# A change to a kernel

A Trainium2 kernel in raw Bass. Each change is traced through the code before it is run; then its result is given, and at the end why.

## The inputs

From the reference program:

~~~python
D_MODEL = 1024
BATCH = 1
SEQ = 512
DEPTH = 1
CHUNK = 64
MIX_WIDTH = D_MODEL
GM_WIDTH = MIX_WIDTH // 2
GM_BLOCK = 128
GM_GROUPS = 4
GM_CH = GM_WIDTH // GM_GROUPS
MLA_HEADS = 8
QK_NOPE = 64
QK_ROPE = 32
QK_DIM = QK_NOPE + QK_ROPE
V_DIM = 64
MLA_WIDTH = MLA_HEADS * V_DIM
Q_LORA = 384
KV_LORA = 256
ROPE_THETA = 10000.0
Q_BLOCK = 128
IN_COLS = 2 * GM_WIDTH + Q_LORA + KV_LORA + QK_ROPE
N_EXPERTS = 64
TOP_K = 8
N_GROUPS = 8
TOPK_GROUPS = 4
EXPERT_FF = 256
SHARED_FF = 256
ROUTED_SCALE = 2.5
EXPERT_BLOCK = 8
EPS = 1e-6
kernel_name = "hybrid_gmlp_mla_moe_adaln_trunk"
_drawn_inputs = setup_inputs
def setup_inputs(seed: int = 0) -> dict:
    key = jax.random.key(seed)
    ks = jax.random.split(key, 32)
    L, D = DEPTH, D_MODEL
    def nrm(k, shape, scale):
        return jax.random.normal(k, shape, dtype=jnp.float32) * scale
    def gain(k, shape):
        return 1.0 + 0.02 * jax.random.normal(k, shape, dtype=jnp.float32)
    offset = jax.random.randint(ks[2], (BATCH, 1), 0, 256, dtype=jnp.int32) * CHUNK
    positions = offset + jnp.arange(SEQ, dtype=jnp.int32)[None, :]
    return {
        "x": nrm(ks[0], (BATCH, SEQ, D), 1.0),
        "c": nrm(ks[1], (BATCH, D), 1.0),
        "positions": positions,
        "norm_mix_g": gain(ks[3], (L, D)),
        "norm_ffn_g": gain(ks[4], (L, D)),
        "w_ada": nrm(ks[5], (L, D, 6 * D), 0.5 * D ** -0.5),
        "b_ada": nrm(ks[6], (L, 6 * D), 0.02),
        "w_in": nrm(ks[7], (L, D, IN_COLS), D ** -0.5),
        "gm_ln_g": gain(ks[8], (L, GM_GROUPS, GM_CH)),
        "gm_ln_b": nrm(ks[9], (L, GM_GROUPS, GM_CH), 0.02),
        "gm_ws": nrm(ks[10], (L, GM_GROUPS, GM_BLOCK, GM_BLOCK), GM_BLOCK ** -0.5),
        "gm_bs": gain(ks[11], (L, GM_GROUPS, GM_BLOCK)),
        "q_a_g": gain(ks[12], (L, Q_LORA)),
        "w_q_up": nrm(ks[13], (L, Q_LORA, MLA_HEADS * QK_DIM), Q_LORA ** -0.5),
        "kv_a_g": gain(ks[14], (L, KV_LORA)),
        "w_kv_up": nrm(ks[15], (L, KV_LORA, MLA_HEADS * (QK_NOPE + V_DIM)), KV_LORA ** -0.5),
        "q_norm_g": gain(ks[16], (L, QK_DIM)),
        "k_norm_g": gain(ks[17], (L, QK_DIM)),
        "out_norm_g": gain(ks[18], (L, MIX_WIDTH)),
        "w_out": nrm(ks[19], (L, MIX_WIDTH, D), MIX_WIDTH ** -0.5),
        "w_router": nrm(ks[20], (L, D, N_EXPERTS), D ** -0.5),
        "router_bias": nrm(ks[21], (L, N_EXPERTS), 0.01),
        "w_exp_gate": nrm(ks[22], (L, N_EXPERTS, D, EXPERT_FF), D ** -0.5),
        "w_exp_up": nrm(ks[23], (L, N_EXPERTS, D, EXPERT_FF), D ** -0.5),
        "w_exp_down": nrm(ks[24], (L, N_EXPERTS, EXPERT_FF, D), EXPERT_FF ** -0.5),
        "w_sh_gate": nrm(ks[25], (L, D, SHARED_FF), D ** -0.5),
        "w_sh_up": nrm(ks[26], (L, D, SHARED_FF), D ** -0.5),
        "w_sh_down": nrm(ks[27], (L, SHARED_FF, D), SHARED_FF ** -0.5),
    }
def setup_inputs(seed=0):
    import zlib
    import numpy as np
    out = dict(_drawn_inputs(seed))
    spreads = {}
    factors = {'norm_mix_g': 4.232,
     'gm_ln_g': 27.906,
     'gm_ln_b': 32.392,
     'gm_bs': 23.117,
     'q_a_g': 8.0,
     'kv_a_g': 4.703,
     'q_norm_g': 5.923,
     'k_norm_g': 8.0,
     'out_norm_g': 3.948,
     'norm_ffn_g': 2.926}
    for name, (base, spread) in spreads.items():
        noise = np.random.default_rng([zlib.crc32(name.encode()), seed]).standard_normal(out[name].shape)
        drawn = base * np.exp(spread * noise) if base else spread * noise
        out[name] = __import__('jax').numpy.asarray(drawn.astype(out[name].dtype))
    for name, factor in factors.items():
        out[name] = (out[name] * factor).astype(out[name].dtype)
    return out
~~~

## The kernel

This version passes the check below. Parts that the changes do not touch are left out, as marked.

~~~python
from contextlib import ExitStack
import numpy as np
import concourse.bass as bass
from concourse import mybir
F32 = mybir.dt.float32
F32R = mybir.dt.float32r
I32 = mybir.dt.int32
ALU = mybir.AluOpType
ACT = mybir.ActivationFunctionType
AX = mybir.AxisListType
P = 128
KB = 1024
# ... lines 13 to 25 left out
def trunk_kernel(nc, a, out):
    S, D = a["x"].shape[1:]
    T = S // P
    C = D // P
    GW = a["gm_ln_g"].shape[1] * a["gm_ln_g"].shape[2]
    GG, GB = a["gm_ws"].shape[1:3]
    QL, KL = a["q_a_g"].shape[1], a["kv_a_g"].shape[1]
    QC, KC = QL // P, KL // P
    QD = a["q_norm_g"].shape[1]
    H = a["w_q_up"].shape[2] // QD
    KVD = a["w_kv_up"].shape[2] // H
    VD = (D - GW) // H
    NOPE = KVD - VD
    ROPE = QD - NOPE
    RH = ROPE // 2
    IN = a["w_in"].shape[2]
    LAT = IN - 2 * GW
    NE, _, FF = a["w_exp_gate"].shape[1:]
    FC = FF // P
    EG = NE // N_GROUPS
    BANK = 512
    ADA = a["w_ada"].shape[2] // BANK
    ADA_FIRST = 4
    HK = C // 2
    MAXX = 32
    NSMALL = 9
    scale = float(QD) ** -0.5
# ... lines 53 to 55 left out
    with ExitStack() as ctx:
# ... lines 57 to 59 left out
        def at(name, kb, shape, dt=F32):
            return nc.alloc_sbuf_tensor_at(name, shape, dt, offset=base + int(kb * KB))
        def sem(name):
            return ctx.enter_context(nc.semaphore(name))
        bank = [ctx.enter_context(nc.psum_tensor(f"bank{i}", [P, BANK], F32)) for i in range(8)]
        x = at("x_sb", 0, [P, T, D])
        mod = at("mod_rows", 16, [P, 6, D])
        GATE1, SH2, G2, GATE2 = 2, 3, 4, 5
        w_u = at("w_u_sb", 40, [P, C, GW])
        w_v = at("w_v_sb", 56, [P, C, GW])
        w_lat = at("w_lat_sb", 72, [P, C, LAT])
        ada_w = [at(f"ada_w{i}", kb, [P, C, BANK]) for i, kb in enumerate((94, 110, 40))]
        h = at("h_sb", 126, [P, T, D])
        hT = at("hT", 143, [P, C, S])
        first_w = [at(f"first_w{i}", kb, [P, HK, D]) for i, kb in enumerate((94, 110, 167, 40))]
# ... lines 75 to 89 stand in the diff
        w_q_high = at("w_q_high", 80, [P, QC, H * QD], F32R)
        w_q_low = at("w_q_low", 126, [P, QC, H * QD], F32R)
        w_kv_high = [at(f"w_kv_high{i}", kb, [P, H * KVD], F32R) for i, kb in enumerate((159, 89))]
        w_kv_low = at("w_kv_low", 135, [P, KC, H * KVD], F32R)
        latT_high = at("latT_high", 56, [P, QC + KC, S], F32R)
# ... lines 95 to 115 stand in the diff
        sco = at("sco", 151, [P, T, NE])
        bia = at("bia", 152, [P, T, NE])
# ... lines 118 to 130 left out
        runs = at("runs", 133, [P, 3 * NE])
# ... lines 132 to 135 left out
        HC = C // 2
# ... lines 137 to 164 left out
        def small(name, shape, dt=F32):
# ... lines 166 to 169 left out
        ident = small("ident", [P, P])
# ... lines 171 to 175 left out
        part = small("part", [P, 1])
        backward = small("backward", [P, T])
        epsc = small("epsc", [P, 1])
# ... lines 179 to 183 left out
        lnst = small("lnst", [P, T * GG, 6])
        lnmv = small("lnmv", [P, T * GG, 2])
        latss = small("latss", [P, T, 2])
        qkss = small("qkss", [P, 2, T, H])
        oss = small("oss", [P, T, 2])
        xeT_high.append(at("xeT_high1", place[0], [P, C, P], F32R))
        xeT_low.append(at("xeT_low1", place[0] + 4, [P, C, P], F32R))
        ln_g = small("ln_g", [P, GW])
        ln_b = small("ln_b", [P, GW])
        ws_raw = small("ws_raw", [P, GG, GB])
        lsq = at("lsq", 18, [P, QL])
        ws_low = small("ws_low", [P, GG, GB])
        bsT = small("bsT", [P, GG])
        qa_g = small("qa_g", [P, QC])
        kva_g = small("kva_g", [P, KC])
        qn_g = small("qn_g", [P, QD])
        kn_g = small("kn_g", [P, QD])
        on_g = small("on_g", [P, C])
# ... lines 202 to 206 left out
        cos = small("cos", [P, T, RH])
        sin = small("sin", [P, T, RH])
# ... lines 209 to 221 left out
        ld = {n: sem("ld_" + n) for n in ("x", "c", "pos", "gmix", "gffn", "small", "ws", "wlat", "wv", "wu", "wq", "wr", "wsh", "wsd")}
# ... lines 223 to 225 left out
        (consts, dve_step, pool_step, silu_c, rs_ok, col_ok, col_mm, ada_dve, acc_ok, ada_mm, mod_ok, gains_ok,
         ss_ok, std_ok, h_ok, hT_tr, hT_raw, hT_ok, wsT_tr, wsT_ok, proj_mm, proj_ok) = (sem(n) for n in (
            "consts", "dve_step", "pool_step", "silu_c", "rs_ok", "col_ok", "col_mm", "ada_dve", "acc_ok", "ada_mm",
            "mod_ok", "gains_ok", "ss_ok", "std_ok", "h_ok", "hT_tr", "hT_raw", "hT_ok", "wsT_tr", "wsT_ok", "proj_mm", "proj_ok"))
        (stats_ok, vstats_ok, vstd_ok, lstd_ok, lrstd_ok, latn_ok, latT_tr, latT_ok, v_ok, gate_mm, gate_ok, kpe_ok, up_mm, up_ok, sq_ok,
# ... lines 231 to 240 stand in the diff
            "flip_set", "key_ok", "key_tr", "found_ok", "found_tr", "foundT_ok", "flip_mm", "src_ok", "wts_ok", "st_add", "w_ok"))
        (sgu_mm, ssilu_ok, shw_ok, shT_tr, shT_ok, sd_mm, sh_ok) = (sem(n) for n in (
            "sgu_mm", "ssilu_ok", "shw_ok", "shT_tr", "shT_ok", "sd_mm", "sh_ok"))
        ld_gu = [[sem(f"ld_gu{half}_{i}") for i in range(2)] for half in range(2)]
# ... lines 245 to 248 left out
        (d_high_ok, d_low_ok, xe_high_ok, xe_low_ok, hwT_high_ok, hwT_low_ok, gu_mm0, st_y, bias_zero, wup_high_ok, wup_ok, latT_low_ok, wout_high_ok, wout_ok, mixT_high_ok, mixT_low_ok) = (sem(n) for n in (
            "d_high_ok", "d_low_ok", "xe_high_ok", "xe_low_ok", "hwT_high_ok", "hwT_low_ok", "gu_mm0", "st_y", "bias_zero", "wup_high_ok", "wup_ok", "latT_low_ok", "wout_high_ok", "wout_ok", "mixT_high_ok", "mixT_low_ok"))
# ... lines 251 to 272 left out
        apart_sem = {"sp": sem("sp_apart"), "pool": sem("pool_apart")}
# ... lines 274 to 296 left out
        x_dram = a["x"].rearrange("b (t p) d -> p (b t) d", p=P)
# ... lines 298 to 301 left out
        NL = len(lat_cuts)
        V0 = T * NL
        U0 = V0 + T
        NI = T * H
# ... lines 306 to 311 stand in the diff
            sp.dma_start(cT[:], a["c"].rearrange("b (p c) -> p (b c)", c=C)).then_inc(ld["c"], 16)
            w_in_v = a["w_in"][0].rearrange("(p c) n -> p c n", c=C)
            for n in range(ADA_FIRST):
                s, k0 = divmod(n, 2)
                src = w_ada_v[:, k0 * HK:(k0 + 1) * HK, s * D:(s + 1) * D]
# ... lines 317 to 325 left out
            for j in range(ADA_FIRST, ADA):
                i, _ = ada_buffer(j)
# ... lines 328 to 330 left out
                if j == ADA_FIRST + 2:
                    sp.dma_start(w_v[:], w_in_v[:, :, GW:2 * GW]).then_inc(ld["wv"], 16)
                if j == ADA_FIRST + 4:
                    sp.wait_ge(hT_tr, 2 * T)
                    sp.dma_start(w_q[:], a["w_q_up"][0].rearrange("(p c) n -> p c n", c=QC)).then_inc(ld["wq"], 16)
# ... lines 336 to 349 stand in the diff
            sp.wait_ge(out_mm, 2 * T)
            for dst, name in ((ws_g, "w_sh_gate"), (ws_u, "w_sh_up")):
                sp.dma_start(dst[:], a[name][0].rearrange("(p c) n -> p c n", c=C)).then_inc(ld["wsh"], 16)
            sp.wait_ge(h2_ok, T)
            sp.dma_start(h2_dram[(T - 1) * P:T * P, 0:D], h2[:, T - 1]).then_inc(st_h2, 16)
            sp.dma_start(ws_d[:], a["w_sh_down"][0].rearrange("(p c) n -> p c n", c=FC)).then_inc(ld["wsd"], 16)
            def load_gate_up(e, i, half):
                for m, w in enumerate(("w_exp_gate", "w_exp_up")):
                    src = a[w][0, bass.ds(e, 1)].rearrange("o (p c) n -> p (o c) n", c=C)[:, half * HC:(half + 1) * HC, :]
                    sp.dma_start(w_gu[half][i][:, m], src).then_inc(ld_gu[half][i], 16)
            def load_down(e, i):
                src = a["w_exp_down"][0, bass.ds(e, 1)].rearrange("o (p c) n -> p (o c) n", c=FC)
# ... lines 362 to 391 left out
        def _(pool):
# ... lines 393 to 409 left out
            pool.wait_ge(ld["ws"], 16)
            pool.affine_select(out=ws_low[:], in_=ws_raw[:], compare_op=ALU.is_ge, fill=0.0, base=0, pattern=[[0, GG], [-1, GB]], channel_multiplier=1).then_inc(consts, 1)
            for t in range(T):
                pool.wait_ge(proj_ok, (t + 1) * NL)
# ... lines 414 to 426 stand in the diff
            pool.wait_ge(selm_ok, 1)
            pool.affine_select(out=flip[:], in_=ones[:], compare_op=ALU.is_equal, fill=0.0, base=1 - P, pattern=[[1, P]], channel_multiplier=1).then_inc(flip_set, 1)
# ... lines 429 to 473 left out
        def _(pe):
            def three_passes(dst, xh, xl, wh, wl, start, stop):
                pe.matmul(dst, xh, wh, start=start, stop=False)
                pe.matmul(dst, xh, wl, start=False, stop=False)
                return pe.matmul(dst, xl, wh, start=False, stop=stop)
# ... lines 479 to 499 left out
            def projection(i, t, w, n0, n1):
                if i >= 4:
                    pe.wait_ge(proj_ok, i - 3)
                for c in range(C):
                    if i == 0:
                        pe.wait_ge(hT_ok, c + 1)
                    last = pe.matmul(bank[2 + i % 4][:, 0:n1 - n0], hT[:, c, t * P:(t + 1) * P], w[:, c, n0:n1], start=(c == 0), stop=(c == C - 1))
                last.then_inc(proj_mm, 1)
# ... lines 508 to 533 left out
            for c in range(QC + KC):
                for t in range(T):
                    src = lat[:, t, c:QL:QC] if c < QC else lat[:, t, QL + c - QC:QL + KL:KC]
# ... lines 537 to 543 left out
            for t in range(T):
                for m in range(4):
                    i = 4 * t + m
                    if i >= 8:
                        pe.wait_ge(up_ok, i - 7)
                    c0, cn, n0, n1 = (0, QC, m * HQ, (m + 1) * HQ) if m < 2 else (QC, KC, (m - 2) * HV, (m - 1) * HV)
                    tokens = slice(t * P, (t + 1) * P)
                    for c in range(cn):
# ... lines 552 to 583 stand in the diff
                pe.wait_ge(exp_ok, i + 1)
                if i >= NTB:
                    pe.wait_ge(pT_ok, i - NTB + 1)
                for kb in range(t + 1):
                    last = pe.transpose(bank[NSB + i % NTB][:, kb * P:(kb + 1) * P], prob[i % NPB][:, kb * P:(kb + 1) * P], ident[:])
                last.then_inc(pT_tr, 1)
            def weighted_values(i):
                t, hd = divmod(i, H)
                pe.wait_ge(pT_ok, i + 1)
                if hd == 0 and t >= 2:
                    pe.wait_ge(o_ok, t - 1)
# ... lines 595 to 629 stand in the diff
                for half in range(2):
                    i = 2 * t + half
                    if i >= 2:
                        pe.wait_ge(h2T_ok, i - 1)
                    for c4 in range(4):
# ... lines 635 to 640 stand in the diff
                    h2_transposes(t + 1)
                pe.wait_ge(h2T_ok, 2 * t + 2)
                for c in range(C):
                    last = pe.matmul(bank[6][:, t * NE:(t + 1) * NE], h2T[:, c, t * P:(t + 1) * P], w_r[:, c, :], start=(c == 0), stop=(c == C - 1))
# ... lines 645 to 775 left out
        def _(act):
# ... lines 777 to 810 left out
            def load_smalls():
                act.dma_start(ws_raw[:], a["gm_ws"].rearrange("l g t s -> t (l g) s")).then_inc(ld["ws"], 16)
                smalls = [
                    (ln_g[:], bcast(a["gm_ln_g"].rearrange("l g c -> l (g c)"), GW)),
                    (ln_b[:], bcast(a["gm_ln_b"].rearrange("l g c -> l (g c)"), GW)),
                    (bsT[:], a["gm_bs"].rearrange("l g t -> t (l g)")),
                    (qa_g[:], a["q_a_g"].rearrange("l (p c) -> p (l c)", c=QC)),
# ... lines 818 to 824 stand in the diff
                for dst, src in smalls:
                    act.dma_start(dst, src, allow_slow_non_contiguous=True).then_inc(ld["small"], 16)
            for t in range(T):
                for m, (n0, n1) in enumerate(lat_cuts):
# ... lines 829 to 848 left out
            def gelu(dst, i, t):
                act.wait_ge(proj_mm, i + 1)
                act.activation(dst[:, t, :], bank[2 + i % 4][:, 0:GW], ACT.Gelu).then_inc(proj_ok, 1)
# ... lines 852 to 854 left out
            for c in range(QC + KC):
                act.wait_ge(latT_tr, c + 1)
                gain = qa_g[:, c:c + 1] if c < QC else kva_g[:, c - QC:c - QC + 1]
                if c == 0:
                    act.wait_ge(ld["small"], 16 * NSMALL)
                    act.wait_ge(ada_dve, ADA)
# ... lines 861 to 866 stand in the diff
                for m in range(4):
                    i = 4 * t + m
                    act.wait_ge(up_mm, i + 1)
                    if m < 2:
                        act.copy(q[:, t, m * HH:(m + 1) * HH, :], bank[i % 8][:, 0:HH * QD].rearrange("p (h d) -> p h d", h=HH)).then_inc(up_ok, 1)
                    else:
# ... lines 873 to 895 stand in the diff
                if i >= NPB:
                    act.wait_ge(pT_tr, i - NPB + 1)
                act.activation(prob[i % NPB][:, 0:(t + 1) * P], bank[i % NSB][:, 0:(t + 1) * P], ACT.Exp, bias=nmax[:, t, hd:hd + 1],
                               accum_out=den[:, t, hd:hd + 1]).then_inc(exp_ok, 1)
            def prob_copy(i):
                t, hd = divmod(i, H)
                act.wait_ge(pT_tr, i + 1)
                if i >= NPB:
                    act.wait_ge(av_mm, i - NPB + 1)
                act.copy(probT[i % NPB][:, 0:(t + 1) * P], bank[NSB + i % NTB][:, 0:(t + 1) * P]).then_inc(pT_ok, 1)
            exponential(0)
            for i in range(NI):
# ... lines 908 to 922 stand in the diff
            for t in range(T - 1):
# ... lines 924 to 1034 left out
        def _(dve):
            steps = [0]
            def link(ins):
                steps[0] += 1
                ins.then_inc(dve_step, 1)
                dve.wait_ge(dve_step, steps[0])
# ... lines 1041 to 1086 left out
            def ada_block(j):
# ... lines 1088 to 1094 left out
                for c in range(1, C):
                    ins = dve.scalar_tensor_tensor(acc[n % 3][:], w[:, c, :], cact[:, c:c + 1], acc[n % 3][:], ALU.mult, ALU.add)
# ... lines 1097 to 1117 left out
            dve.reciprocal(latss[:], latss[:]).then_inc(lrstd_ok, 1)
            for j in range(ADA_FIRST + T + 1, ADA):
                ada_block(j)
# ... lines 1121 to 1178 stand in the diff
                dve.wait_ge(s_mm, i + 1)
                link(dve.memset(bank[i % NSB][0:CHUNK, t * P + CHUNK:(t + 1) * P], NEG))
                dve.tensor_reduce(nmax[:, t, hd:hd + 1], bank[i % NSB][:, 0:(t + 1) * P], AX.X, ALU.max, negate=True).then_inc(nmax_ok, 1)
            def outputs(t):
                dve.wait_ge(av_mm, (t + 1) * H)
# ... lines 1184 to 1229 stand in the diff
            dve.wait_ge(sco_ok, 1)
            dve.wait_ge(st_h2, 16 * T)
            dve.wait_ge(h2T_tr, 2 * T)
            link(dve.tensor_tensor(bia[:], sco[:], rbias[:].unsqueeze(1).to_broadcast([P, T, NE]), ALU.add))
# ... lines 1234 to 1432 left out
~~~

## The check

Each version is built for the chip and then run in the instruction-level simulator with its race detector on. The run must end, and the outputs must be finite and agree with the reference within bounds. A version can fail by a data race, a semaphore race, a deadlock, NaN or inf, wrong values, a read of memory that it has not written, or a refusal by the build. The simulator fills memory that was never written with NaN and refuses most reads of bytes that still belong to an earlier tile.

## Change 1, to the kernel above

~~~diff
--- before.py
+++ after.py
@@ -75,15 +75,17 @@
         acc_sh1 = at("acc_sh1", 159, [P, D])
         acc_g1 = at("acc_g1", 28, [P, D])
         bias0 = [at(f"bias0_{i}", kb, [P, BANK]) for i, kb in enumerate((163, 165, 16))]
-        u = at("u_sb", 159, [P, T, GW])
+        u = at("u_sb", 16, [P, T, GW])
         v = at("v_sb", 167, [P, T, GW])
+        vn = at("vn_sb", 175, [P, T, GW])
         lat = at("lat_sb", 175, [P, T, LAT])
         w_q = at("w_q_sb", 126, [P, QC, H * QD])
         w_kv = at("w_kv_sb", 135, [P, KC, H * KVD])
         q = at("q_sb", 96, [P, T, H, QD])
         k = at("k_sb", 108, [P, T, H, QD])
-        sq = at("sq_sb", 120, [P, 2, H, QD])
-        rt = [at(f"rope_t{i}", 120 + 2 * i, [P, T, H, RH]) for i in range(4)]
+        sq = [at(f"sq_sb{i}", 6 * i, [P, 2, H, QD]) for i in range(2)]
+        rt = [[at(f"rope_t{s}_{i}", kb + 0.5 * i, [P, H, RH]) for i in range(4)] for s, kb in enumerate((12, 124))]
+        turn = [[at(f"turn{s}_{i}", 14 + s + 0.25 * i, [P, T, RH]) for i in range(4)] for s in range(2)]
         vv = at("vv_sb", 72, [P, T, H, VD])
         qT = at("qT", 80, [P, H, S])
         kT = at("kT", 159, [P, H, S])
@@ -95,21 +97,21 @@
         latT_low = [at(f"latT_low{i}", kb, [P, S], F32R) for i, kb in enumerate((66, 68, 70, 163, 165))]
         assert (QC, KC) == (3, 2)
         NPB = 3
-        NSB, NTB = 4, 2
+        NSB, NTB = 3, 2
+        FILL = 3
         prob = [at(f"prob{i}", 112 + 2 * i, [P, S]) for i in range(NPB)]
         probT = [at(f"probT{i}", 118 + 2 * i, [P, S]) for i in range(NPB)]
-        mixed = at("mixed", 143, [P, T, D])
-        osq = at("osq", 130, [P, D])
+        mixed = at("mixed", 0, [P, T, D])
+        osq = at("osq", 124, [P, GW])
         w_out = at("w_out_sb", 40, [P, C, D])
-        w_out_high = [at(f"w_out_high{i}", kb, [P, C // 4, D], F32R) for i, kb in enumerate((96, 104, 175, 134))]
+        w_out_high = [at(f"w_out_high{i}", kb, [P, C // 4, D], F32R) for i, kb in enumerate((96, 104, 126, 134))]
         w_out_low = at("w_out_low", 40, [P, C, D], F32R)
-        mixT_high = at("mixT_high", 80, [P, C, S], F32R)
-        mixT_low = at("mixT_low", 159, [P, C, S], F32R)
-        h2 = at("h2_sb", 143, [P, T, D])
+        mixT_high = [at(f"mixT_high{i}", kb, [P, C, 2 * P], F32R) for i, kb in enumerate((143, 159))]
+        mixT_low = [at(f"mixT_low{i}", kb, [P, C, 2 * P], F32R) for i, kb in enumerate((151, 167))]
+        h2 = at("h2_sb", 80, [P, T, D])
         h2T = at("h2T", 112, [P, C, S])
-        w_r = at("w_r_sb", 128, [P, C, NE])
-        xtmp = at("xtmp", 130, [P, D])
-        gffn = at("gffn", 124, [P, D])
+        w_r = at("w_r_sb", 183, [P, C, NE])
+        gffn = at("gffn", 175, [P, D])
         ws_g = at("ws_g", 159, [P, C, FF])
         ws_u = at("ws_u", 167, [P, C, FF])
         ws_d = at("ws_d", 175.5, [P, FC, D])
@@ -231,10 +233,10 @@
          ssq_ok, qstd_ok, ang_ok, trig_ok, qk_ok, qkT_tr, qkT_ok) = (sem(n) for n in (
             "stats_ok", "vstats_ok", "vstd_ok", "lstd_ok", "lrstd_ok", "latn_ok", "latT_tr", "latT_ok", "v_ok", "gate_mm", "gate_ok", "kpe_ok",
             "up_mm", "up_ok", "sq_ok", "ssq_ok", "qstd_ok", "ang_ok", "trig_ok", "qk_ok", "qkT_tr", "qkT_ok"))
-        (s_mm, nmax_ok, exp_ok, pT_tr, pT_ok, av_mm, o_ok, mix_v, oss_ok, ostd_ok, orstd_ok, mix_ok, mixT_tr, out_mm,
+        (s_mm, nmax_ok, exp_ok, pT_tr, pT_ok, av_mm, o_ok, u_ok, oss_ok, ostd_ok, wout_gain, ld_x2, mixT_tr, out_mm,
          x1_ok, ss2_ok, std2_ok, h2_ok, st_h2, h2T_tr, h2T_ok, rt_mm, sco_ok, selm_ok, pos_mm, lmat_ok, list_mm,
          list_ok) = (sem(n) for n in (
-            "s_mm", "nmax_ok", "exp_ok", "pT_tr", "pT_ok", "av_mm", "o_ok", "mix_v", "oss_ok", "ostd_ok", "orstd_ok", "mix_ok",
+            "s_mm", "nmax_ok", "exp_ok", "pT_tr", "pT_ok", "av_mm", "o_ok", "u_ok", "oss_ok", "ostd_ok", "wout_gain", "ld_x2",
             "mixT_tr", "out_mm", "x1_ok", "ss2_ok", "std2_ok", "h2_ok", "st_h2", "h2T_tr", "h2T_ok", "rt_mm",
             "sco_ok", "selm_ok", "pos_mm", "lmat_ok", "list_mm", "list_ok"))
         flip_set, key_ok, key_tr, found_ok, found_tr, foundT_ok, flip_mm, src_ok, wts_ok, st_add, w_ok = (sem(n) for n in (
@@ -306,6 +308,12 @@
         EXTRA0 = NE // 2
         HW = HC // 2
         ups = [(w_q_high[:], w_q_low[:], w_q[:])] + [(w_kv_high[c][:], w_kv_low[:, c], w_kv[:, c]) for c in range(KC)]
+        MIXED = ((0, 1), (0, 0), (1, 0), (1, 1), (2, 0), (2, 1), (3, 0), (3, 1))
+        MIXED_BANK = (FILL, FILL, FILL, FILL, FILL, 4, 5, 6)
+        MIXED_AT = {2 * H + 1 + 2 * n: n for n in range(4)}
+        OUT_BANKS = ((0, 1), (2, 7), (4, 5))
+        U_LAST = {(H * tt - 2) // 2 - 1: tt for tt in range(1, T)}
+        GATE_AT = {3 * H // 2 + g: g for g in range(GG)}
         block = ctx.enter_context(nc.Block())
         @block.sync
         def _(sp):
@@ -336,14 +344,18 @@
                     sp.dma_start(w_kv[:], a["w_kv_up"][0].rearrange("(p c) n -> p c n", c=KC)).then_inc(ld["wq"], 16)
             sp.wait_ge(ada_dve, ADA)
             sp.dma_start(w_u[:], w_in_v[:, :, 0:GW]).then_inc(ld["wu"], 16)
-            w_out_v = a["w_out"][0].rearrange("(p c) n -> p c n", c=C)
+            w_out_v = a["w_out"][0].rearrange("(c p) n -> p c n", p=P)
             sp.wait_ge(up_mm, 4 * T)
             sp.dma_start(w_out[:, C // 2:C], w_out_v[:, C // 2:C]).then_inc(ld_wout[1], 16)
             sp.wait_ge(proj_mm, U0 + T)
             sp.dma_start(w_out[:, 0:C // 2], w_out_v[:, 0:C // 2]).then_inc(ld_wout[0], 16)
             sp.dma_start(w_r[:], a["w_router"][0].rearrange("(p c) n -> p c n", c=C)).then_inc(ld["wr"], 16)
-            sp.wait_ge(qk_ok, 2)
+            sp.wait_ge(gate_mm, GG)
             sp.dma_start(gffn[:], bcast(a["norm_ffn_g"], D)).then_inc(ld["gffn"], 16)
+            for t in range(T):
+                sp.wait_ge(mixT_tr, 2 * t + 2)
+                sp.wait_ge(oss_ok, t + 1)
+                sp.dma_start(x[:, t], x_dram[:, t]).then_inc(ld["x"] if t < 2 else ld_x2, 16)
             for t in range(T - 1):
                 sp.wait_ge(h2_ok, t + 1)
                 sp.dma_start(h2_dram[t * P:(t + 1) * P, 0:D], h2[:, t]).then_inc(st_h2, 16)
@@ -414,13 +426,19 @@
                 if t == 0:
                     pool.wait_ge(ada_dve, ADA)
                 pool.tensor_copy(k[:, t, :, NOPE:QD], lat[:, t, QL + KL:LAT].unsqueeze(1).to_broadcast([P, H, ROPE])).then_inc(kpe_ok, 1)
-            pool.wait_ge(qk_ok, 2)
+            pool.wait_ge(v_ok, 1)
+            pool.wait_ge(ld["small"], 16 * NSMALL)
+            pool.wait_ge(mod_ok, 2)
             for n, i in enumerate((2, 3, 0, 1)):
                 if n % 2 == 0:
                     pool.wait_ge(ld_wout[i // 2], 16)
                 if n == 2:
                     pool.wait_ge(qkT_tr, 4 * T)
                 part_of = slice(i * (C // 4), (i + 1) * (C // 4))
+                for c in range(i * (C // 4), (i + 1) * (C // 4)):
+                    last = pool.scalar_tensor_tensor(w_out[:, c], w_out[:, c], on_g[:, c:c + 1], mod[:, GATE1], ALU.mult, ALU.mult)
+                last.then_inc(wout_gain, 1)
+                pool.wait_ge(wout_gain, n + 1)
                 pool.tensor_copy(w_out_high[i][:], w_out[:, part_of]).then_inc(wout_high_ok, 1)
                 pool.wait_ge(wout_high_ok, n + 1)
                 pool.tensor_tensor(w_out_low[:, part_of], w_out[:, part_of], w_out_high[i][:].bitcast(F32), ALU.subtract).then_inc(wout_ok, 1)
@@ -552,32 +570,59 @@
                         wh, wl = (w_q_high[:, c, n0:n1], w_q_low[:, c, n0:n1]) if m < 2 else (w_kv_high[c][:, n0:n1], w_kv_low[:, c, n0:n1])
                         last = three_passes(bank[i % 8][:, 0:n1 - n0], latT_high[:, c0 + c, tokens], latT_low[c0 + c][:, tokens], wh, wl, c == 0, c == cn - 1)
                     last.then_inc(up_mm, 1)
-            pe.wait_ge(ld["wu"], 16)
-            pe.wait_ge(up_ok, 4 * T)
-            for t in range(T):
-                projection(U0 + t, t, w_u, 0, GW)
-            def head_transposes(s, src):
-                pe.wait_ge(qk_ok, s + 1)
-                for t in range(T):
-                    for half in range(2):
-                        i = s * 2 * T + 2 * t + half
-                        if i >= 4:
-                            pe.wait_ge(qkT_ok, i - 3)
-                        for hh in range(4):
-                            last = pe.transpose(bank[2 + i % 4][0:QD, hh * P:(hh + 1) * P], src[:, t, half * 4 + hh, :], ident[:])
-                        last.then_inc(qkT_tr, 1)
-            pe.wait_ge(proj_ok, U0 + T)
-            head_transposes(0, q)
-            pe.wait_ge(v_ok, 1)
-            for g in range(GG):
-                pe.matmul(bank[(7, 0, 1, 6)[g]][:], ws_raw[:, g, :], v[:, :, g * P:(g + 1) * P], start=True, stop=True).then_inc(gate_mm, 1)
-            head_transposes(1, k)
-            pe.wait_ge(qkT_ok, 4 * T)
-            pe.wait_ge(gate_ok, GG)
+            def head_transposes(t):
+                for j, (src, half) in enumerate(((q, 0), (q, 1), (k, 0), (k, 1))):
+                    n = 4 * t + j
+                    if j % 2 == 0:
+                        pe.wait_ge(qk_ok, 2 * t + j // 2 + 1)
+                    if t < 2:
+                        pe.wait_ge(up_ok, 4 * t + 9 + j)
+                    else:
+                        pe.wait_ge(qkT_ok, n - 3)
+                    for hh in range(4):
+                        last = pe.transpose(bank[j if t == 0 else 4 + j][0:QD, hh * P:(hh + 1) * P], src[:, t, half * 4 + hh, :], ident[:])
+                    last.then_inc(qkT_tr, 1)
+            def u_part(t, c):
+                if c == 0:
+                    if t == 0:
+                        pe.wait_ge(ld["wu"], 16)
+                        pe.wait_ge(qkT_ok, 4)
+                    else:
+                        pe.wait_ge(proj_ok, U0 + t)
+                ins = pe.matmul(bank[FILL][:, 0:GW], hT[:, c, t * P:(t + 1) * P], w_u[:, c, :], start=(c == 0), stop=(c == C - 1))
+                if c == C - 1:
+                    ins.then_inc(proj_mm, 1)
+            def gate(g):
+                if g == 0:
+                    pe.wait_ge(proj_ok, U0 + T)
+                    pe.wait_ge(v_ok, 1)
+                else:
+                    pe.wait_ge(gate_ok, g)
+                pe.matmul(bank[FILL][:], ws_raw[:, g, :], vn[:, :, g * P:(g + 1) * P], start=True, stop=True).then_inc(gate_mm, 1)
+            def mixed_transposes(n):
+                t, half = MIXED[n]
+                if n == 0:
+                    pe.wait_ge(gate_ok, GG)
+                elif n <= 4:
+                    pe.wait_ge(mixT_low_ok, n)
+                if half:
+                    pe.wait_ge(o_ok, t + 1)
+                for c4 in range(4):
+                    c = half * 4 + c4
+                    last = pe.transpose(bank[MIXED_BANK[n]][:, c4 * P:(c4 + 1) * P], mixed[:, t, c * P:(c + 1) * P], ident[:])
+                last.then_inc(mixT_tr, 1)
+            head_transposes(0)
+            head_transposes(1)
+            for c in range(C):
+                u_part(0, c)
+            head_transposes(2)
+            head_transposes(3)
             def scores(i):
                 t, hd = divmod(i, H)
                 if i >= NSB:
                     pe.wait_ge(exp_ok, i - NSB + 1)
+                if i == 0:
+                    pe.wait_ge(qkT_ok, 4)
                 pe.matmul(bank[i % NSB][:, 0:(t + 1) * P], qT[0:QD, hd, t * P:(t + 1) * P], kT[0:QD, hd, 0:(t + 1) * P], start=True, stop=True).then_inc(s_mm, 1)
             def prob_transposes(i):
                 t, hd = divmod(i, H)
@@ -595,35 +640,47 @@
                 for kb in range(t + 1):
                     last = pe.matmul(bank[6 + t % 2][:, hd * VD:(hd + 1) * VD], probT[i % NPB][:, kb * P:(kb + 1) * P], vv[:, kb, hd, :], start=(kb == 0), stop=(kb == t))
                 last.then_inc(av_mm, 1)
+            filler = [(t, c) for t in range(1, T) for c in range(C)]
+            def fill(n):
+                for _ in range(min(n, len(filler))):
+                    u_part(*filler.pop(0))
             for i in range(NSB - 1):
                 scores(i)
+            fill(2)
+            pe.wait_ge(qkT_ok, 4 * T)
             prob_transposes(0)
             for i in range(NI):
                 if i + NSB - 1 < NI:
                     scores(i + NSB - 1)
+                fill(2)
+                if i in GATE_AT:
+                    gate(GATE_AT[i])
+                if i in MIXED_AT:
+                    mixed_transposes(MIXED_AT[i])
                 if i + 1 < NI:
                     prob_transposes(i + 1)
                 weighted_values(i)
-            pe.wait_ge(mix_ok, 1)
-            pe.wait_ge(mix_v, 1)
-            for c in range(C):
-                if c >= 6:
-                    pe.wait_ge(mixT_low_ok, c - 5)
-                for t in range(T):
-                    last = pe.transpose(bank[c % 6][:, t * P:(t + 1) * P], mixed[:, t, c::C], ident[:])
-                last.then_inc(mixT_tr, 1)
+            for n in range(4, 2 * T):
+                mixed_transposes(n)
             pe.wait_ge(wout_ok, 4)
-            pe.wait_ge(mixT_low_ok, C)
-            for t in range(T):
-                tokens = slice(t * P, (t + 1) * P)
+            for t in range(T):
+                tokens = slice(t % 2 * P, (t % 2 + 1) * P)
                 for m in range(2):
                     i = 2 * t + m
                     cols = slice(m * BANK, (m + 1) * BANK)
-                    if i >= 4:
-                        pe.wait_ge(x1_ok, i - 3)
-                    for c in range(C):
-                        last = three_passes(bank[i % 4][:], mixT_high[:, c, tokens], mixT_low[:, c, tokens],
-                                            w_out_high[c // 2][:, c % 2, cols], w_out_low[:, c, cols], c == 0, c == C - 1)
+                    if i == 1:
+                        pe.wait_ge(o_ok, T)
+                    if i == 2:
+                        pe.wait_ge(mixT_low_ok, 2 * T - 1)
+                    if i >= 3:
+                        pe.wait_ge(x1_ok, i - 2)
+                    if i == 4:
+                        pe.wait_ge(mixT_low_ok, 2 * T)
+                    for half in range(2):
+                        for c4 in range(4):
+                            c = half * 4 + c4
+                            last = three_passes(bank[OUT_BANKS[i % 3][half]][:], mixT_high[t // 2][:, c, tokens], mixT_low[t // 2][:, c, tokens],
+                                                w_out_high[c // 2][:, c % 2, cols], w_out_low[:, c, cols], c4 == 0, c4 == 3)
                     last.then_inc(out_mm, 1)
             def h2_transposes(t):
                 pe.wait_ge(h2_ok, t + 1)
@@ -635,6 +692,7 @@
                         last = pe.transpose(bank[4 + i % 2][:, c4 * P:(c4 + 1) * P], h2[:, t, half * 4 + c4::C], ident[:])
                     last.then_inc(h2T_tr, 1)
             pe.wait_ge(ld["wr"], 16)
+            pe.wait_ge(x1_ok, 6)
             h2_transposes(0)
             for t in range(T):
                 if t + 1 < T:
@@ -818,7 +876,7 @@
                     (kva_g[:], a["kv_a_g"].rearrange("l (p c) -> p (l c)", c=KC)),
                     (qn_g[:], bcast(a["q_norm_g"], QD)),
                     (kn_g[:], bcast(a["k_norm_g"], QD)),
-                    (on_g[:], a["out_norm_g"].rearrange("l (p c) -> p (l c)", c=C)),
+                    (on_g[:], a["out_norm_g"].rearrange("l (c p) -> p (l c)", p=P)),
                     (rbias[:], bcast(a["router_bias"], NE)),
                 ]
                 assert len(smalls) == NSMALL
@@ -861,6 +919,9 @@
                 act.activation(latT_high[:, c, :], bank[2 + c][:], ACT.Copy, scale=gain).then_inc(latT_ok, 1)
             act.wait_ge(vstats_ok, 1)
             act.activation(lnmv[:, :, 1], lnmv[:, :, 1], ACT.Sqrt, bias=epsc[:]).then_inc(vstd_ok, 1)
+            def qk_std(t):
+                act.wait_ge(ssq_ok, 2 * t + 2)
+                act.activation(qkss[:, :, t, :], qkss[:, :, t, :], ACT.Sqrt, bias=epsc[:], scale=1.0 / QD).then_inc(qstd_ok, 1)
             act.wait_ge(kpe_ok, T)
             HH = H // 2
             for t in range(T):
@@ -873,23 +934,36 @@
                         src = bank[i % 8][:].rearrange("p (h d) -> p h d", h=HH)
                         act.copy(k[:, t, (m - 2) * HH:(m - 1) * HH, 0:NOPE], src[:, :, 0:NOPE])
                         act.copy(vv[:, t, (m - 2) * HH:(m - 1) * HH, :], src[:, :, NOPE:KVD]).then_inc(up_ok, 1)
+                    if m == 1 and t in (1, 2):
+                        qk_std(t - 1)
                 for s, z in enumerate((q, k)):
-                    if t:
-                        act.wait_ge(ssq_ok, 2 * (t - 1) + s + 1)
+                    if t >= 2:
+                        act.wait_ge(ssq_ok, 2 * (t - 2) + s + 1)
                     act.wait_ge(up_ok, 4 * t + 2 * s + 2)
-                    act.activation(sq[:, s], z[:, t], ACT.Square).then_inc(sq_ok, 1)
-            act.wait_ge(ssq_ok, 2 * T)
-            act.activation(qkss[:], qkss[:], ACT.Sqrt, bias=epsc[:], scale=1.0 / QD).then_inc(qstd_ok, 1)
-            act.wait_ge(gains_ok, 1)
-            for t in range(T):
-                gelu(u, U0 + t, t)
-            for i in range(4 * T):
-                s, r = divmod(i, 2 * T)
-                t, half = divmod(r, 2)
-                act.wait_ge(qkT_tr, i + 1)
-                if s and r == 0:
-                    act.wait_ge(gate_ok, GG)
-                act.copy((qT, kT)[s][0:QD, half * 4:half * 4 + 4, t * P:(t + 1) * P], bank[2 + i % 4][0:QD, :].rearrange("p (h n) -> p h n", h=4)).then_inc(qkT_ok, 1)
+                    act.activation(sq[t % 2][:, s], z[:, t], ACT.Square).then_inc(sq_ok, 1)
+            qk_std(2)
+            def head_copies(t):
+                for j in range(4):
+                    half = j % 2
+                    act.wait_ge(qkT_tr, 4 * t + j + 1)
+                    act.copy((qT, kT)[j // 2][0:QD, half * 4:half * 4 + 4, t * P:(t + 1) * P], bank[j if t == 0 else 4 + j][0:QD, :].rearrange("p (h n) -> p h n", h=4)).then_inc(qkT_ok, 1)
+            head_copies(0)
+            head_copies(1)
+            qk_std(3)
+            act.wait_ge(proj_mm, U0 + 1)
+            act.activation(u[:, 0], bank[FILL][:, 0:GW], ACT.Gelu).then_inc(proj_ok, 1)
+            head_copies(2)
+            head_copies(3)
+            def u_copy(t):
+                act.wait_ge(proj_mm, U0 + t + 1)
+                act.copy(u[:, t], bank[FILL][:, 0:GW]).then_inc(proj_ok, 1)
+            def u_gelu():
+                act.wait_ge(proj_ok, U0 + T)
+                act.activation(u[:, 1:T], u[:, 1:T], ACT.Gelu).then_inc(u_ok, 1)
+            def mixed_high(n):
+                t, half = MIXED[n]
+                act.wait_ge(mixT_tr, n + 1)
+                act.copy(mixT_high[t // 2][:, half * 4:half * 4 + 4, t % 2 * P:(t % 2 + 1) * P], bank[MIXED_BANK[n]][:].rearrange("p (c n) -> p c n", c=4)).then_inc(mixT_high_ok, 1)
             def exponential(i):
                 t, hd = divmod(i, H)
                 act.wait_ge(nmax_ok, i + 1)
@@ -908,15 +982,16 @@
                 if i + 1 < NI:
                     exponential(i + 1)
                 prob_copy(i)
-            act.wait_ge(oss_ok, 1)
+                if i in U_LAST:
+                    u_copy(U_LAST[i])
+                    if U_LAST[i] == T - 1:
+                        u_gelu()
+                if i in MIXED_AT:
+                    mixed_high(MIXED_AT[i])
+            for n in range(4, 2 * T):
+                mixed_high(n)
+            act.wait_ge(oss_ok, T)
             act.activation(oss[:], oss[:], ACT.Sqrt, bias=epsc[:], scale=1.0 / GW).then_inc(ostd_ok, 1)
-            act.wait_ge(orstd_ok, 1)
-            for t in range(T):
-                last = act.activation(mixed[:, t, GW:D], mixed[:, t, GW:D], ACT.Copy, scale=oss[:, t, 1:2])
-            last.then_inc(mix_ok, 1)
-            for c in range(C):
-                act.wait_ge(mixT_tr, c + 1)
-                act.activation(mixT_high[:, c, :], bank[c % 6][:], ACT.Copy, scale=on_g[:, c:c + 1]).then_inc(mixT_high_ok, 1)
             def std2(t):
                 act.wait_ge(ss2_ok, t + 1)
                 act.activation(ss[:, t:t + 1], ss[:, t:t + 1], ACT.Sqrt, bias=epsc[:], scale=1.0 / D).then_inc(std2_ok, 1)
@@ -1121,58 +1196,62 @@
             for i, (high, low, whole) in enumerate(ups):
                 dve.wait_ge(wup_high_ok, i + 1)
                 dve.tensor_tensor(low, whole, high.bitcast(F32), ALU.subtract).then_inc(wup_ok, 1)
+            def v_sums(t):
+                dve.wait_ge(proj_ok, V0 + t + 1)
+                for g in range(GG):
+                    last = dve.bn_stats(lnst[:, t * GG + g, :], v[:, t, g * P:(g + 1) * P])
+                link(last)
+                for g in range(GG):
+                    last = dve.bn_aggr(lnmv[:, t * GG + g, :], lnst[:, t * GG + g, :])
+                return last
+            for t in range(T - 1):
+                v_sums(t)
             for c in range(QC + KC):
                 dve.wait_ge(latT_ok, c + 1)
                 gain = qa_g[:, c:c + 1] if c < QC else kva_g[:, c - QC:c - QC + 1]
                 dve.scalar_tensor_tensor(latT_low[c][:], bank[2 + c][:], gain, latT_high[:, c, :].bitcast(F32), ALU.mult, ALU.subtract).then_inc(latT_low_ok, 1)
-            for t in range(T):
-                dve.wait_ge(proj_ok, V0 + t + 1)
-                for g in range(GG):
-                    last = dve.bn_stats(lnst[:, t * GG + g, :], v[:, t, g * P:(g + 1) * P])
-            link(last)
-            for i in range(T * GG):
-                last = dve.bn_aggr(lnmv[:, i, :], lnst[:, i, :])
-            last.then_inc(vstats_ok, 1)
+            v_sums(T - 1).then_inc(vstats_ok, 1)
+            dve.wait_ge(ld["small"], 16 * NSMALL)
+            dve.wait_ge(trig_ok, 2)
+            link(dve.tensor_scalar(qn_g[:], qn_g[:], scale, None, ALU.mult))
+            for s, gain in enumerate((qn_g, kn_g)):
+                for i, (wave, r0) in enumerate(((cos, NOPE), (sin, NOPE + RH), (sin, NOPE), (cos, NOPE + RH))):
+                    dve.tensor_tensor(turn[s][i][:], wave[:], gain[:, r0:r0 + RH].unsqueeze(1).to_broadcast([P, T, RH]), ALU.mult)
+            link(dve.tensor_tensor(qn_g[:, 0:NOPE], qn_g[:, 0:NOPE], kn_g[:, 0:NOPE], ALU.mult))
             dve.wait_ge(vstd_ok, 1)
             link(dve.reciprocal(lnmv[:, :, 1], lnmv[:, :, 1]))
-            dve.wait_ge(ld["small"], 16 * NSMALL)
+            dve.wait_ge(kpe_ok, T)
             for t in range(T):
                 for g in range(GG):
                     s = t * GG + g
-                    last = dve.tensor_scalar(v[:, t, g * P:(g + 1) * P], v[:, t, g * P:(g + 1) * P], lnmv[:, s, 0:1], lnmv[:, s, 1:2], ALU.subtract, ALU.mult)
+                    last = dve.tensor_scalar(vn[:, t, g * P:(g + 1) * P], v[:, t, g * P:(g + 1) * P], lnmv[:, s, 0:1], lnmv[:, s, 1:2], ALU.subtract, ALU.mult)
             link(last)
-            link(dve.tensor_tensor(v[:], v[:], ln_g[:].unsqueeze(1).to_broadcast([P, T, GW]), ALU.mult))
-            dve.tensor_tensor(v[:], v[:], ln_b[:].unsqueeze(1).to_broadcast([P, T, GW]), ALU.add).then_inc(v_ok, 1)
-            link(dve.tensor_scalar(qn_g[:], qn_g[:], scale, None, ALU.mult))
-            for i in range(2 * T):
-                t, s = divmod(i, 2)
-                dve.wait_ge(sq_ok, i + 1)
-                dve.tensor_reduce(qkss[:, s, t, :], sq[:, s], AX.X, ALU.add).then_inc(ssq_ok, 1)
-            dve.wait_ge(qstd_ok, 1)
-            link(dve.reciprocal(qkss[:], qkss[:]))
-            dve.wait_ge(trig_ok, 2)
-            dve.wait_ge(ssq_ok, 2 * T)
-            for s, (z, gain) in enumerate(((q, qn_g), (k, kn_g))):
-                for t in range(T):
+            def normed_turned(t):
+                for s in range(2):
+                    dve.wait_ge(sq_ok, 2 * t + s + 1)
+                    dve.tensor_reduce(qkss[:, s, t, :], sq[t % 2][:, s], AX.X, ALU.add).then_inc(ssq_ok, 1)
+                dve.wait_ge(qstd_ok, t + 1)
+                link(dve.reciprocal(qkss[:, :, t, :], qkss[:, :, t, :]))
+                for s, z in enumerate((q, k)):
                     last = dve.tensor_tensor(z[:, t], z[:, t], qkss[:, s, t, :].unsqueeze(2).to_broadcast([P, H, QD]), ALU.mult)
                 link(last)
-                for t in range(T):
-                    last = dve.tensor_tensor(z[:, t], z[:, t], gain[:].unsqueeze(1).to_broadcast([P, H, QD]), ALU.mult)
-                link(last)
-                z1, z2 = z[:, :, :, NOPE:NOPE + RH], z[:, :, :, NOPE + RH:QD]
-                cb = cos[:].unsqueeze(2).to_broadcast([P, T, H, RH])
-                sb_ = sin[:].unsqueeze(2).to_broadcast([P, T, H, RH])
-                dve.tensor_tensor(rt[0][:], z1, cb, ALU.mult)
-                dve.tensor_tensor(rt[1][:], z2, sb_, ALU.mult)
-                dve.tensor_tensor(rt[2][:], z1, sb_, ALU.mult)
-                link(dve.tensor_tensor(rt[3][:], z2, cb, ALU.mult))
-                dve.tensor_tensor(z1, rt[0][:], rt[1][:], ALU.subtract)
-                dve.tensor_tensor(z2, rt[2][:], rt[3][:], ALU.add).then_inc(qk_ok, 1)
-                dve.wait_ge(qk_ok, s + 1)
-            dve.wait_ge(proj_ok, U0 + T)
-            for g in range(GG):
+                dve.tensor_tensor(q[:, t, :, 0:NOPE], q[:, t, :, 0:NOPE], qn_g[:, 0:NOPE].unsqueeze(1).to_broadcast([P, H, NOPE]), ALU.mult)
+                for s, z in enumerate((q, k)):
+                    z1, z2 = z[:, t, :, NOPE:NOPE + RH], z[:, t, :, NOPE + RH:QD]
+                    for i, part in enumerate((z1, z2, z1, z2)):
+                        last = dve.tensor_tensor(rt[s][i][:], part, turn[s][i][:, t].unsqueeze(1).to_broadcast([P, H, RH]), ALU.mult)
+                    link(last)
+                    dve.tensor_tensor(z1, rt[s][0][:], rt[s][1][:], ALU.subtract)
+                    dve.tensor_tensor(z2, rt[s][2][:], rt[s][3][:], ALU.add).then_inc(qk_ok, 1)
+            for t in range(T):
+                normed_turned(t)
+            link(dve.tensor_tensor(vn[:], vn[:], ln_g[:].unsqueeze(1).to_broadcast([P, T, GW]), ALU.mult))
+            dve.tensor_tensor(vn[:], vn[:], ln_b[:].unsqueeze(1).to_broadcast([P, T, GW]), ALU.add).then_inc(v_ok, 1)
+            def gated(g):
                 dve.wait_ge(gate_mm, g + 1)
-                dve.scalar_tensor_tensor(mixed[:, :, g * P:(g + 1) * P], bank[(7, 0, 1, 6)[g]][:].rearrange("p (t n) -> p t n", t=T), bsT[:, g:g + 1],
+                if g == 0:
+                    dve.wait_ge(u_ok, 1)
+                dve.scalar_tensor_tensor(mixed[:, :, g * P:(g + 1) * P], bank[FILL][:].rearrange("p (t n) -> p t n", t=T), bsT[:, g:g + 1],
                                          u[:, :, g * P:(g + 1) * P], ALU.add, ALU.mult).then_inc(gate_ok, 1)
             def row_max(i):
                 t, hd = divmod(i, H)
@@ -1184,46 +1263,59 @@
                 link(dve.reciprocal(den[:, t, :], den[:, t, :]))
                 dve.tensor_tensor(mixed[:, t, GW:D].rearrange("p (h d) -> p h d", h=H), bank[6 + t % 2][:].rearrange("p (h d) -> p h d", h=H),
                                   den[:, t, :].unsqueeze(2).to_broadcast([P, H, VD]), ALU.mult).then_inc(o_ok, 1)
+            def square_sums(t):
                 dve.wait_ge(o_ok, t + 1)
+                dve.wait_ge(gate_ok, GG)
                 for s in range(2):
-                    last = dve.tensor_tensor_reduce(osq[:, s * GW:(s + 1) * GW], mixed[:, t, s * GW:(s + 1) * GW], mixed[:, t, s * GW:(s + 1) * GW], 1.0, 0.0, ALU.mult, ALU.add, oss[:, t, s:s + 1])
-                if t < T - 1:
-                    link(last)
-                else:
-                    last.then_inc(oss_ok, 1)
-            dve.wait_ge(gate_ok, GG)
+                    last = dve.tensor_tensor_reduce(osq[:], mixed[:, t, s * GW:(s + 1) * GW], mixed[:, t, s * GW:(s + 1) * GW], 1.0, 0.0, ALU.mult, ALU.add, oss[:, t, s:s + 1])
+                    if s == 0:
+                        link(last)
+                last.then_inc(oss_ok, 1)
+                dve.wait_ge(oss_ok, t + 1)
+            def mixed_low(n):
+                t, half = MIXED[n]
+                dve.wait_ge(mixT_high_ok, n + 1)
+                part = (slice(None), slice(half * 4, half * 4 + 4), slice(t % 2 * P, (t % 2 + 1) * P))
+                dve.tensor_tensor(mixT_low[t // 2][part], bank[MIXED_BANK[n]][:].rearrange("p (c n) -> p c n", c=4), mixT_high[t // 2][part].bitcast(F32), ALU.subtract).then_inc(mixT_low_ok, 1)
             for i in range(NI):
                 row_max(i)
                 if i % H == 3 and i > H:
                     outputs(i // H - 1)
+                if i - 2 in GATE_AT:
+                    gated(GATE_AT[i - 2])
+                if i - 3 in MIXED_AT:
+                    mixed_low(MIXED_AT[i - 3])
+                if i in (NI - 4, NI - 2):
+                    square_sums((i - NI + 4) // 2)
             outputs(T - 1)
-            dve.wait_ge(ostd_ok, 1)
-            dve.reciprocal(oss[:], oss[:]).then_inc(orstd_ok, 1)
-            dve.wait_ge(orstd_ok, 1)
-            for t in range(T):
-                last = dve.tensor_scalar(mixed[:, t, 0:GW], mixed[:, t, 0:GW], oss[:, t, 0:1], None, ALU.mult)
-            last.then_inc(mix_v, 1)
-            for c in range(C):
-                dve.wait_ge(mixT_high_ok, c + 1)
-                dve.scalar_tensor_tensor(mixT_low[:, c, :], bank[c % 6][:], on_g[:, c:c + 1], mixT_high[:, c, :].bitcast(F32), ALU.mult, ALU.subtract).then_inc(mixT_low_ok, 1)
+            for n in range(4, 2 * T):
+                mixed_low(n)
+            square_sums(T - 2)
+            square_sums(T - 1)
             dve.wait_ge(ld["gffn"], 16)
             dve.wait_ge(mod_ok, ADA - ADA_FIRST)
             dve.scalar_tensor_tensor(mod[:, G2], mod[:, G2], 1.0, gffn[:], ALU.add, ALU.mult).then_inc(gains_ok, 1)
             dve.wait_ge(gains_ok, 2)
             def residual(t):
+                if t == 0:
+                    dve.wait_ge(ld["x"], 48)
+                if t == 2:
+                    dve.wait_ge(ld_x2, 32)
                 for m in range(2):
                     i = 2 * t + m
                     cols = slice(m * BANK, (m + 1) * BANK)
                     dve.wait_ge(out_mm, i + 1)
-                    dve.tensor_tensor(xtmp[:, cols], bank[i % 4][:], mod[:, GATE1, cols], ALU.mult).then_inc(x1_ok, 1)
-                    dve.wait_ge(x1_ok, i + 1)
-                    link(dve.tensor_tensor(x[:, t, cols], x[:, t, cols], xtmp[:, cols], ALU.add))
+                    link(dve.scalar_tensor_tensor(x[:, t, cols], bank[OUT_BANKS[i % 3][0]][:], oss[:, t, 0:1], x[:, t, cols], ALU.mult, ALU.add))
+                    dve.scalar_tensor_tensor(x[:, t, cols], bank[OUT_BANKS[i % 3][1]][:], oss[:, t, 1:2], x[:, t, cols], ALU.mult, ALU.add).then_inc(x1_ok, 1)
+                dve.wait_ge(x1_ok, 2 * t + 2)
                 dve.tensor_tensor_reduce(h2[:, t], x[:, t], x[:, t], 1.0, 0.0, ALU.mult, ALU.add, ss[:, t:t + 1]).then_inc(ss2_ok, 1)
             def norm2(t):
                 dve.wait_ge(std2_ok, t + 1)
                 link(dve.reciprocal(ss[:, t:t + 1], ss[:, t:t + 1]))
                 link(dve.scalar_tensor_tensor(h2[:, t], x[:, t], ss[:, t:t + 1], mod[:, G2], ALU.mult, ALU.mult))
                 dve.tensor_tensor(h2[:, t], h2[:, t], mod[:, SH2], ALU.add).then_inc(h2_ok, 1)
+            dve.wait_ge(ostd_ok, 1)
+            link(dve.reciprocal(oss[:], oss[:]))
             for t in range(T):
                 residual(t)
                 norm2(t)
~~~

### Trace

1. Hunks in order, no judgement.
 - Buffers: `u` to 16, `vn` at 175, `sq`, `rt`, `turn` inside the old `x` bytes (0 to 16) plus 124; `NSB, NTB = 3, 2`, `FILL = 3`; `mixed` to 0, `osq` to 124, `w_out_high[2]` to 126, `mixT_high`/`mixT_low` halved at 143/159 and 151/167, `h2` to 80, `w_r` to 183, `gffn` to 175.
 - Semaphores: `u_ok`, `wout_gain`, `ld_x2` replace `mix_v`, `orstd_ok`, `mix_ok`. Schedule tables are added: `MIXED`, `MIXED_BANK`, `MIXED_AT`, `OUT_BANKS`, `U_LAST`, `GATE_AT`.
 - SP: new `w_out` view, `gffn` after `gate_mm`, `x` reloaded per tile.
 - Pool: gains folded into `w_out`.
 - PE: heads transposed per tile, u projection and gate spread over attention in bank 3, mixed transposes, out projection over two banks each.
 - ACT: `on_g` view, `qk_std`, `head_copies`, `u_copy`, `mixed_high`.
 - DVE: `v_sums`, `turn`, `normed_turned`, `gated`, `square_sums`, `mixed_low`, new residual.

2. Old `x` bytes. `sq[i]` is 2*8*96*4 = 6144 bytes, so 0 to 12 KiB. `rt[0]` takes four 512-byte pieces, 12 to 14; `turn` takes eight pieces of 256 bytes, 14 to 16. No overlap inside. `mixed` takes 0 to 16 later. `gated(0)` is issued by DVE after all of `normed_turned`, and ACT's `sq` writes are ordered through `sq_ok`. Does the reload of `x[:, t]` hit a live `mixed[:, t]`? It waits `mixT_tr` 2t+2 and `oss_ok` t+1; `MIXED` places both halves of tile 0 at n = 0, 1 and tile 3 at n = 6, 7. The reload closes.

3. Head transposes. Tile 0 uses banks 0 to 3 and waits `up_ok` 9+j, whose last user is i = 8+j, the same bank. Tile 1 uses banks 4 to 7 and waits 13+j, again the last user. Tile 2, j = 0 (n = 8), waits `qkT_ok` 5, the copy of n = 4 from bank 4. All match. `u_part(0, 0)` waits `qkT_ok` 4, so bank 3 has been emptied first.

4. Which banks does attention use now? Scores: `bank[i % NSB]`, banks 0, 1, 2. Probability transposes, in a line the diff leaves as it was: `pe.transpose(bank[NSB + i % NTB][:, kb * P:(kb + 1) * P], ...)`. With `NSB` = 3 and `NTB` = 2 this is bank 3 for even i and bank 4 for odd i. Weighted values: banks 6 and 7. The filler writes `bank[FILL][:, 0:GW]`, bank 3. Bank 5 is used by neither. Is bank 3 shared by two live streams?

5. First trips on PE. `scores(0)`, `scores(1)`, then `fill(2)`: `u_part(1, 0)` waits `proj_ok` U0+1 and starts a group in bank 3, and `u_part(1, 1)` adds to it. Next `prob_transposes(0)` waits `exp_ok` 1 and writes columns 0:128 of bank 3, then increments `pT_tr`. Trip i = 0: `scores(2)` has no `exp_ok` wait, since 2 < NSB. `fill(2)` then issues `u_part(1, 2)` and `u_part(1, 3)`; for c > 0 the function has no wait. Both write all 512 columns of bank 3.

6. The ACT side: `prob_copy(0)` waits `pT_tr` 1 and reads `bank[NSB + 0]`, bank 3, columns 0:128, then increments `pT_ok`. Does PE wait for that before `u_part(1, 2)`? PE's first `pT_ok` wait is in `weighted_values(0)`, after the fill and after `prob_transposes(1)`. So no wait separates the PE write from the ACT read. The Trainium skill's PSUM page says that a TensorE write and a ScalarE read in one bank and quadrant at the same time raise a collision, and that the bank must be guarded by semaphore. This pair is unordered.

7. The values suffer as well. The transpose of i = 0 overwrites the partial sum of u in columns 0:128, and later u matmuls add onto probabilities before or after they are copied. Middle trip i = 2: `prob_transposes(2)` waits `pT_ok` 1 and again writes bank 3 inside the u group. These are wrong values.

8. Gate and mixed transposes. `gate(0)` at i = 12 writes bank 3 while `prob_transposes(12)`, issued in the previous trip, targets bank 3. PE reaches `gate(0)` before `weighted_values(12)` waits for `pT_ok` 13, so ACT's copy can be reading then. `gate(0)` waits only `proj_ok` and `v_ok`. The same defect repeats.

9. hT life. The filler has 24 pieces: two before the loop and two in each of i = 0 to 10. `mixT_high[0]` at 143 is first written after `mixT_tr` 1, issued at i = 17, so `hT` is dead by then.

10. `w_r` is 8*64*4 = 2048 bytes at 187392. `ws_d` starts at 179712 and holds 2*1024*4 = 8192 bytes, ending at 187904: 512 bytes of overlap, `w_r` c = 0 and 1. SP loads `ws_d` after `h2_ok` T. The router matmul of tile 3 comes only after PE waits `h2_ok` 4 for its transposes, so it reads `w_r` with nothing holding the DMA back. This is a second unordered pair, later in the run.

11. Other moves. `h2T` 112 to 128 overlaps `w_out_high[2]` 126 to 134, but PE issues `h2_transposes(0)` after all out matmuls, so its copies follow them. `w_out_high[0]` waits `qkT_tr` 4T before covering `q`. `gffn` over `vn` waits `gate_mm` GG. These close.

12. Weighing. The bank 3 pair in steps 5 and 6 has no ordering on any schedule and stands in the first attention trip, ahead of the `w_r` overlap. No cyclic wait appears in the traced lines. The forecast is a data race between the u projection's matmuls and ACT's read of the transposed probabilities in PSUM bank 3.

Verdict before the run: it fails with a data race (chance of passing: 2 in 100).

### Result

The version was refused by the build.

~~~text
ValueError: I-631: Engine Pool is invalid for TensorScalarPtr instruction. Must be DVE. A scalar_tensor_tensor runs only on the Vector engine (DVE), and the compiler refuses the program. Use nc.vector.scalar_tensor_tensor
  line 1522, in kernel: trunk_kernel(nc, aps, out)
  line 403, in trunk_kernel: @block.gpsimd
  line 439, in _: last = pool.scalar_tensor_tensor(w_out[:, c], w_out[:, c], on_g[:, c:c + 1], mod[:, GATE1], ALU.mult, ALU.mult)
~~~

## Trying a fix

I-631 refuses `pool.scalar_tensor_tensor(w_out[:, c], ...)`: its TensorScalarPtr form must be on DVE. The change put it on Pool to fold `on_g` and `mod[:, GATE1]` into `w_out`; the other printed uses are on DVE. Two Pool `tensor_tensor` products with broadcast operands keep the fold there. The second reads the first's output, so `wout_gain` must count both: 2n+1, then 2n+2. Moving the work to DVE would disturb its attention order. The refusal hides two faults of the change that the trace found. Steps 4 to 8: bank 3 is both `FILL` and `NSB + 0`; adding one puts probabilities in banks 4 and 5. Step 10: `w_r` at 183 KiB overlaps `ws_d`, which ends at 183.5; it can start there.

~~~diff
--- before.py
+++ after.py
@@ -111,5 +111,5 @@
         h2 = at("h2_sb", 80, [P, T, D])
         h2T = at("h2T", 112, [P, C, S])
-        w_r = at("w_r_sb", 183, [P, C, NE])
+        w_r = at("w_r_sb", 183.5, [P, C, NE])
         gffn = at("gffn", 175, [P, D])
         ws_g = at("ws_g", 159, [P, C, FF])
@@ -436,8 +436,8 @@
                     pool.wait_ge(qkT_tr, 4 * T)
                 part_of = slice(i * (C // 4), (i + 1) * (C // 4))
-                for c in range(i * (C // 4), (i + 1) * (C // 4)):
-                    last = pool.scalar_tensor_tensor(w_out[:, c], w_out[:, c], on_g[:, c:c + 1], mod[:, GATE1], ALU.mult, ALU.mult)
-                last.then_inc(wout_gain, 1)
-                pool.wait_ge(wout_gain, n + 1)
+                pool.tensor_tensor(w_out[:, part_of], w_out[:, part_of], on_g[:, part_of].unsqueeze(2).to_broadcast([P, C // 4, D]), ALU.mult).then_inc(wout_gain, 1)
+                pool.wait_ge(wout_gain, 2 * n + 1)
+                pool.tensor_tensor(w_out[:, part_of], w_out[:, part_of], mod[:, GATE1].unsqueeze(1).to_broadcast([P, C // 4, D]), ALU.mult).then_inc(wout_gain, 1)
+                pool.wait_ge(wout_gain, 2 * n + 2)
                 pool.tensor_copy(w_out_high[i][:], w_out[:, part_of]).then_inc(wout_high_ok, 1)
                 pool.wait_ge(wout_high_ok, n + 1)
@@ -631,5 +631,5 @@
                     pe.wait_ge(pT_ok, i - NTB + 1)
                 for kb in range(t + 1):
-                    last = pe.transpose(bank[NSB + i % NTB][:, kb * P:(kb + 1) * P], prob[i % NPB][:, kb * P:(kb + 1) * P], ident[:])
+                    last = pe.transpose(bank[NSB + 1 + i % NTB][:, kb * P:(kb + 1) * P], prob[i % NPB][:, kb * P:(kb + 1) * P], ident[:])
                 last.then_inc(pT_tr, 1)
             def weighted_values(i):
@@ -977,5 +977,5 @@
                 if i >= NPB:
                     act.wait_ge(av_mm, i - NPB + 1)
-                act.copy(probT[i % NPB][:, 0:(t + 1) * P], bank[NSB + i % NTB][:, 0:(t + 1) * P]).then_inc(pT_ok, 1)
+                act.copy(probT[i % NPB][:, 0:(t + 1) * P], bank[NSB + 1 + i % NTB][:, 0:(t + 1) * P]).then_inc(pT_ok, 1)
             exponential(0)
             for i in range(NI):
~~~

The Pool products use no pointer scalar, and each dependent step waits. Banks 4 and 5 are free once `qkT_ok` reaches 4T, and the last `pT_ok` precedes their mixed transposes. `w_r` now ends at 185.5 KiB, exactly where the dead `lat` ended, so no printed live buffer is touched. The remaining risk is in left-out lines: a buffer that reuses the new `h2` or `w_r` bytes without a wait. That keeps the chance moderate. Chance of passing: 66 in 100.

The patched version passed the check.

The run confirms that the build accepts both Pool `tensor_tensor` products and that the patched version passes the check; it was not run on a chip. The patch cures the refusal and keeps the gain fold on Pool. It gives up the fused product: each part takes two passes with one more wait. DVE is another place for the fold. No run tested the bank and `w_r` edits alone.

## Why change 1 failed

Which engine accepts an instruction form is settled when the program is built, before any question of order arises. The rule comes from the build's own message: this fused form runs only on the Vector engine. Before the change, the Pool loop over these weights held only `pool.tensor_copy` and `pool.tensor_tensor`, and the gains were applied by ACT and DVE after the transposes and the output matmuls.

On a chip. The build refuses this version, so no program exists and nothing reaches a chip.

The trace in hindsight. No step tested the new Pool instruction. Step 1 notes "gains folded into `w_out`" and nothing returns to it; its engine was assumed legal. The diff's other calls of that name are on `dve`, and that contrast called for a check. Step 12 ranked a data race first, but a refusal at build comes before any race.

Steps 4 to 8 find the sharing of bank 3 rightly, and the patched version separates the two uses. Step 7 misplaces one call: `prob_transposes(2)` is issued in trip i = 1, by `prob_transposes(i + 1)`, not in trip i = 2; it still falls inside the u group. Step 10's 512 bytes between `w_r` and `ws_d` are right, but it names tile 3 alone. PE waits `h2_ok` 4 in `h2_transposes(3)`, before the router matmul of tile 2, so at least tiles 2 and 3 are exposed. The patched version moves `w_r` clear of `ws_d`. Neither fault was reported by a run, because the refusal stopped the failing version before it could be simulated.

To carry over. When a change adds a compute instruction to an engine's block, check that this instruction form is accepted on that engine before tracing order; a fused `scalar_tensor_tensor` is refused on Pool, while `tensor_tensor` with broadcast operands was accepted there.
